# A change to a kernel

A Trainium2 kernel in raw Bass. Each change is traced through the code before it is run; then its result is given, and at the end why.

## The inputs

From the reference program:

~~~python
D_MODEL = 1024
BATCH = 1
SEQ = 512
DEPTH = 2
BLOCK = 128
NORM_EPS = 1e-6
SWA_WINDOW = 128
SWA_HEADS = 4
SWA_KV_HEADS = 2
SWA_HEAD_DIM = 64
CONV_WIDTH = 256
CONV_K = 3
MLA_HEADS = 4
MLA_Q_RANK = 256
MLA_KV_RANK = 128
MLA_NOPE_DIM = 64
MLA_ROPE_DIM = 32
MLA_V_DIM = 64
ROPE_THETA = 10000.0
SB_HEADS = 4
SB_HEAD_DIM = 64
GROUP_WIDTH = 256
N_GROUPS = 4
D_MIX = GROUP_WIDTH * N_GROUPS
A_Q = SWA_HEADS * SWA_HEAD_DIM
A_KV = SWA_KV_HEADS * SWA_HEAD_DIM
SB_W = SB_HEADS * SB_HEAD_DIM
IN_SIZES = (A_Q, A_KV, A_KV,
            CONV_WIDTH, CONV_WIDTH, CONV_WIDTH,
            MLA_Q_RANK, MLA_KV_RANK, MLA_ROPE_DIM,
            SB_W, SB_W, SB_W,
            D_MIX)
D_IN = int(sum(IN_SIZES))
SPLIT_IDX = [int(v) for v in np.cumsum(IN_SIZES)[:-1]]
GRID_W = 64
CTX_LEN = 256
HEAD_DIM = 64
ATTN_W = D_MODEL // 2
N_Q_HEADS = ATTN_W // HEAD_DIM
N_KV_HEADS = max(1, N_Q_HEADS // 4)
GQA_GROUP = N_Q_HEADS // N_KV_HEADS
KV_W = N_KV_HEADS * HEAD_DIM
Q0 = 0
def setup_inputs(seed=0):
    out = dict(first_inputs(seed))
    for name, value in second_inputs(seed + 1).items():
        if name != "x":
            out[name + "_2"] = value
    return out
def setup_inputs(seed=0):
    import zlib
    import numpy as np
    out = dict(_drawn_inputs(seed))
    spreads = {}
    factors = {'attn_sinks': 5.289,
     'conv_b': 8.0,
     'mla_q_norm': 5.051,
     'mla_kv_norm': 3.468,
     'ctx_2': 3.787,
     'g_pre_mix_2': 4.657,
     'g_post_mix_2': 4.634,
     'g_pre_ffn_2': 3.259,
     'g_post_ffn_2': 4.749,
     'g_q_2': 8.0,
     'g_k_2': 8.0,
     'b_hy_conv_2': 8.0,
     'hy_b1_2': 8.0,
     'hy_fr1_2': 8.0,
     'hy_b2_2': 7.226,
     'hy_fr2_2': 8.0,
     'b_ffn_conv_2': 8.0}
    for name, (base, spread) in spreads.items():
        noise = np.random.default_rng([zlib.crc32(name.encode()), seed]).standard_normal(out[name].shape)
        drawn = base * np.exp(spread * noise) if base else spread * noise
        out[name] = jnp.asarray(drawn.astype(out[name].dtype))
    for name, factor in factors.items():
        out[name] = (out[name] * factor).astype(out[name].dtype)
    return out
~~~

## The kernel

This version passes the check below. Parts that the changes do not touch are left out, as marked.

~~~python
from contextlib import ExitStack
import concourse.bass as bass
from concourse import mybir
from concourse.alu_op_type import AluOpType as ALU
F32 = mybir.dt.float32
I32 = mybir.dt.int32
F32R = mybir.dt.float32r
ACT = mybir.ActivationFunctionType
AX_X = mybir.AxisListType.X
P = 128
D = 1024
SBUF0 = 1152
# ... lines 13 to 16 left out
T = 512
NT = T // P
A_H, A_D = 4, 64
M_H, M_N, M_R = 4, 64, 32
M_K = M_N + M_R
AQ, AK, AV, CQ, CKV, DQ, DK, DV, BB, BC, BX, GATE = 0, 2, 3, 4, 6, 7, 9, 11, 13, 15, 17, 19
KRC = 27
NH = 28
R1 = 4
W1N = NH + KD
SLOT_TO_H = [AQ, AQ + 1, AK, AV, CQ, CQ + 1, CKV, KRC] + list(range(DQ, KRC))
RM, MODN = 2, 48
MODF, MODH = MODN // DEPTH, 16 // DEPTH
MODR = MODF + MODH
P_PRE, P_POST, P_GRP, P_CW, P_CB, P_GCQ, P_GCKV, P_SINK, NP1 = 0, 8, 16, 24, 30, 32, 34, 35, 39
C_ONES, C_ID, C_END = 0, 128, 804
C_NTRI, C_NONE, C_CAUS, C_PREV, C_SWAP, C_FREQ = 256, 384, 512, 640, 768, 800
C_BD, C_SW2, C_FD, C_END2 = 256, 384, 512, 768
R2 = 4
LC = 256
Q_H, KV_H, H_D = 8, 2, 64
FK = 22
W2N = 14 + KD + 2 * FK + FK
(P_GPM, P_GPOM, P_GPF, P_GPOF, P_GQ, P_GK, P_HCW, P_HCB, P_B1, P_FR1, P_B2, P_FR2, P_HB,
 P_FCW, P_FCB, P_W1, P_W2, P_W3, NP2) = (
    0, 8, 16, 24, 32, 33, 34, 52, 58, 59, 60, 61, 62, 64, 196, 240, 304, 368, 880)
FSTART = 1
INV_2PI = 0.15915494309189535
MAGIC = 12582912.0
TP_A, TP_B, TP_C = 6.28125, 0.0019340515136718750, 1.2556659146e-06
PI = 3.14159274
HALF_PI = 1.5707963267948966
class Link:
    def __init__(self, eng, sem, base):
        self.eng, self.sem, self.base, self.n = eng, sem, base, 0
    def __call__(self, ins):
        ins.then_inc(self.sem, 1)
        self.n += 1
        self.eng.wait_ge(self.sem, self.base + self.n)
LINK_DVE1 = 93
PER1 = dict(
    params=16, w_hi=W1N, w_lo_a=W1N, w_lo_b=W1N, x_squared=KD, x_summed=1, sum_read=8, rstd_ready=8, xs_ready=KD,
    xh_ready=KD, xl_a=4, xl_b=4, yh_ready=KD, yl_a=4, yl_b=4, mod_used=2 * MODN // DEPTH + MODH, mods_ready=2,
    acc_ready=36, acc0_free=18, acc1_free=18, lat_up=8, kr_ready=1, lat_squared=3, lat_summed=2, lat_ready=3,
    qc_in=4, kvc_in=4, swap_ready=5, rot_ready=5, kr_copied=4,
    vt_ready=6, vt_copied=6, sc_ready=32, negmax=32, p_exp=32, p_norm=32, pt_ready=32, pt_copied=32,
    o_ready=16, o_copied=16, z_ready=8, z_ln=8, sp_done=8, sp_summed=4, wz_ready=8, a_exp=8,
    sbo_ready=2, sbo_copied=2, conv_done=2, y_squared=8, y_summed=4, y_normed=8,
    gate_sig=8, gate_mul=8, y_ready=8, z_squared=KD, z_added=KD - 2, z_summed=1, zn_ready=KD // 2, x_updated_a=4, x_updated_b=4,
    link_act=32, link_dve=LINK_DVE1,
)
START = dict(x_updated_a=4, x_updated_b=4, sum_read=1, acc0_free=1, acc1_free=1, rot_ready=1, acc_ready=1, mod_used=1, z_added=1,
             w_lo_a=R1, w_lo_b=R1)
def counts2(blocks, queries_ctx):
    tiles = Q_H * blocks
    return dict(
        w2_hi=W2N, w2_lo_a=W2N, w2_lo_b=W2N, xh2=16, yh2=8, yl2_a=4, yl2_b=4, gt2=FK, gh2=FK,
        loaded2=16, loaded_f=48, tables_f=32, tables_h=32, md_ready=1, x2_squared=16, x2_summed=2, sum2_read=9, rstd2=9,
        xs2=16, xl2=16, acc2=80, acc2_0_free=40, acc2_1_free=40, down_used=20,
        hn_squared=5, hn_summed=5, hn_normed=5, turn_ready=5, hn_turned=5, v2_ready=1, v2_copied=1,
# ... lines 77 to 87 stand in the diff
    acc2="acc_ready", sc2="sc_ready", neg2="negmax", pe2="p_exp", pn2="p_norm", pt2="pt_ready", pc2="pt_copied",
    o2="o_ready", oc2="o_copied", x2_updated_a="x_updated_a", x2_updated_b="x_updated_b")
def base2(name):
    one = SHARED.get(name)
    return START2.get(name, 0) + (DEPTH * PER1[one] + START.get(one, 0) if one else 0)
def freed(j):
    if j < 14:
        return "acc2", j + 1
    if j < 22:
        return "acc2", 20 + (j - 14) + 1
    if j < 22 + 2 * FK:
        return "acc2", 28 + (j - 22) + 1
    d = j - 22 - 2 * FK
    return ("acc2", 72 + 4) if d == 10 else ("down_used", d + 1 if d < 10 else d)
def ends_in(c):
    return [d for d in range(FK - 2) if c * FK <= 8 * d + 7 < (c + 1) * FK]
LATENT_BANKS = (3, 4, 5, 3, 4, 5, 3, 4)
def tiles1():
    swa = [("a", h, i) for i in range(NT) for h in (0, 3, 2, 1)]
    return swa + [("m", h, i) for i in range(NT) for h in range(M_H)]
def mods_before(r):
    return 2 * min(r, 16) + min(max(r - 16, 0), MODH) + 2 * max(r - 16 - MODH, 0)
def slot_of_mod(i):
    return 22 + 2 * i + 1 if i < FK else 22 + 2 * FK + DOWN_MODS[i - FK]
DOWN_MODS = sorted(list(range(20)) + [2, 5, 8, 11, 14, 17])
def build(nc, x_in, ctx_in, pos, w1, mla_w, p1, consts, consts2, cond, wmod, modp, w2, p2, tables, tabs_c, rope2, out):
    with ExitStack() as ctx:
        def sb(name, col, n, dt=F32):
            return nc.alloc_sbuf_tensor_at(name, [P, n], dt, offset=SBUF0 + 4 * col)
        ps_t = ctx.enter_context(nc.psum_tensor("banks", [P, 8 * 512], F32))
        ps = [ps_t[:, i * 512:(i + 1) * 512] for i in range(8)]
        names = list(PER1)
        sm = {n: ctx.enter_context(nc.semaphore(n)) for n in names}
        w_landed = [ctx.enter_context(nc.semaphore(f"w_landed{s}")) for s in range(R1)]
        mod_landed = [ctx.enter_context(nc.semaphore(f"mod_landed{s}")) for s in range(RM)]
        PC, PX = counts2(LC // P, True), counts2(NT, False)
        for name in ("w2_hi", "w2_lo_a", "w2_lo_b"):
            PC[name] = W2N + 2
        sm2 = {n: sm[SHARED[n]] if n in SHARED else ctx.enter_context(nc.semaphore(n)) for n in PX}
        KV1 = ("kv_loaded", "kv_md", "kv_squared", "kv_summed", "kv_rstd", "kv_xs", "kv_xh", "kv_xl", "kv_acc", "kv_taken",
               "kv_ksq", "kv_ksum", "kv_krstd", "kv_tr", "kv_done", "kv_link")
        sk = {n: ctx.enter_context(nc.semaphore(n)) for n in KV1}
        tables_u = [ctx.enter_context(nc.semaphore(f"tables_u{i}")) for i in range(2)]
        conv_left = [ctx.enter_context(nc.semaphore(f"conv_left{i}")) for i in range(2)]
        ctx_loaded = ctx.enter_context(nc.semaphore("ctx_loaded"))
        x_loaded = [ctx.enter_context(nc.semaphore(f"x_loaded{i}")) for i in range(2)]
        par_loaded = ctx.enter_context(nc.semaphore("par_loaded"))
        masks_ready = ctx.enter_context(nc.semaphore("masks_ready"))
        consts_loaded = ctx.enter_context(nc.semaphore("consts_loaded"))
        cond_loaded = ctx.enter_context(nc.semaphore("cond_loaded"))
        waits_passed = ctx.enter_context(nc.semaphore("waits_passed"))
        small_set = ctx.enter_context(nc.semaphore("small_set"))
        rope_ready = ctx.enter_context(nc.semaphore("rope_ready"))
        link_rope = ctx.enter_context(nc.semaphore("link_rope"))
        sin_in = ctx.enter_context(nc.semaphore("sin_in"))
        out_written = ctx.enter_context(nc.semaphore("out_written"))
        x_t = sb("x_t", 0, 4096)
        xh_t, xl_t = sb("xh_t", 4096, 4096, F32R), sb("xl_t", 8192, 4096, F32R)
        xw_t = sb("xw_t", 4096, 8192)
        big = sb("big", 12288, 28 * 512)
# ... lines 148 to 169 left out
        sp_ts = [sb("sp_even", 30720, 2560), big[:, 0:2560]]
        a_t = big[:, 6656:9216]
# ... lines 172 to 178 left out
        H = [big[:, c * 512:(c + 1) * 512] for c in range(28)]
        Y = [y_t[:, c * 512:(c + 1) * 512] for c in range(KD)]
# ... lines 181 to 190 left out
        half_scratch = big[:, 5632:6656]
# ... lines 192 to 221 left out
        def view2(is_ctx):
# ... lines 223 to 226 left out
            return dict(
                L=n, B=b, X=cut(big, KD, 8192) if is_ctx else X, XH=cut(xh_t, KD), XL=cut(xl_t, KD), Y=cut(y_t, KD), PX=cut(big, 8),
                H=cut(big, 28), UC=cut(big, 6, 8 * n), GH=cut(gh_t, FK), GL=cut(gl_t, FK), AG=cut(prob_t, 2), AV=cut(prob_t, 2, 1024),
                SG=cut(v3_t, 2), Z=(cut(y_t, KD), cut(qh_t if is_ctx else xw_t, KD)),
                ZSQ=(cut(big, KD), cut(kh_t, KD) if is_ctx else cut(xw_t, KD, 4096)), HF=[big[:, 14 * n + i * 512:14 * n + (i + 1) * 512] for i in range(b)],
                HP=[big[:, 18 * n + i * 256:18 * n + (i + 1) * 256] for i in range(b)],
                HM=[big[:, 20 * n + i * 256:20 * n + (i + 1) * 256] for i in range(b)],
                DEC=[big[:, 22 * n + i * 512:22 * n + (i + 1) * 512] for i in range(b)],
                ZT=big[0:33, 26 * n:27 * n], HABS=big[:, 26 * n:26 * n + 256], H12=big[0:64, 27 * n:28 * n],
                FG=[big[:, 14 * n + i * 512:14 * n + (i + 1) * 512] for i in range(b)],
                UT=[big[:, 26 * n + i * 256:26 * n + (i + 1) * 256] for i in range(b)],
                PM=[big[:, 14 * n + i * 1024:14 * n + (i + 1) * 1024] for i in range(b // 2)],
                UM=[big[:, 18 * n + i * 1024:18 * n + (i + 1) * 1024] for i in range(b // 2)],
                CROSS=[big[:, 22 * n + i * 1024:22 * n + (i + 1) * 1024] for i in range(b // 2)],
                SPEC=[m_t[:, 2048 + i * 1024:3072 + i * 1024] for i in range(b // 2)],
                TC=[TABC[:, i * h:(i + 1) * h] for i in range(b)], TS=[TABS[:, i * h:(i + 1) * h] for i in range(b)],
# ... lines 243 to 248 left out
                tiles=[(i, j, half) for i in range(b) for j in range(4) for half in range(2)],
# ... lines 250 to 252 left out
        def parity(t, b, blocks):
            odd, k = divmod(b, blocks // 2)
            return t.rearrange("p (t e) -> p e t", e=2)[:, odd, k * P:(k + 1) * P]
# ... lines 256 to 263 left out
            def at2(name, i):
                if not is_ctx and l == 0 and name in ("w2_hi", "w2_lo_a", "w2_lo_b") and 1 <= i <= 4:
                    i -= 2
                if not is_ctx and name == "loaded2":
                    i -= 16
                i += base2(name)
                return sm2[name], i if is_ctx else l * PX[name] + PC[name] + i
# ... lines 271 to 311 left out
        def _(sp):
# ... lines 313 to 355 left out
            sp.dma_start(big[:, 8192:10240].rearrange("p (c t) -> p c t", c=KD), ctx_in.rearrange("c p t -> p c t")).then_inc(ctx_loaded, 16)
            def loads2(is_ctx, l):
# ... lines 358 to 360 left out
                n, b, layer = v["L"], v["B"], 0 if is_ctx else l
# ... lines 362 to 380 left out
                sp.dma_start(big[:, 22 * n:22 * n + 512 * b], tab[6][:, 0:512 * b]).then_inc(sm2["loaded_f"], 16)
# ... lines 382 to 430 left out
        def _(pe):
# ... lines 432 to 438 left out
            with pe.Fori(0, DEPTH) as l:
# ... lines 440 to 541 left out
                def half_product(j, part):
                    acc, hi, lo = ps[j % 2], WH[j % 2], WL[j % 2]
                    if part == 0:
# ... lines 545 to 640 left out
                pieces = [(j, part) for j in range(16, NH) for part in range(2)]
# ... lines 642 to 711 left out
            def run2(is_ctx, l):
# ... lines 713 to 715 left out
                n, B, Y2, PX2, TC, TS = v["L"], v["B"], v["Y"], v["PX"], v["TC"], v["TS"]
                tiles = v["tiles"]
# ... lines 718 to 777 left out
                def filter_out():
# ... lines 779 to 781 left out
                    for b in range(B):
# ... lines 783 to 789 left out
                def spectrum(f):
# ... lines 791 to 794 left out
                    for e in (1, 0):
                        bank, half = ps[6 + e], range(e * B // 2, (e + 1) * B // 2)
# ... lines 797 to 803 left out
                def values2():
                    pe.wait_ge(*at2("flt_decayed", B))
                    pe.wait_ge(*at2("acc2_0_free", 1))
                    pe.sem_inc(waits_passed, 1)
                    for b in range(B):
                        mm = pe.transpose(ps[4][:, b * P:(b + 1) * P], PX2[0][:, b * P:(b + 1) * P], ident)
                    mm.then_inc(sm2["v2_ready"], 1)
                def fourier_in():
# ... lines 812 to 815 left out
                    pe.wait_ge(*at2("spec_copied", B // 2))
                    for b in range(B):
                        bank = ps[4 + b]
                        for i in range(2):
                            mm = pe.matmul(bank[:, i * 256:(i + 1) * 256], parity(PX2[6 + i], b, B), cst[:, C_FD:C_FD + 256],
                                           start=True, stop=True)
                        mm.then_inc(sm2["four_ready"], 1)
                between = {1: [lambda: filter_layer(0)], 3: [lambda: filter_layer(1), lambda: head_sum(0)],
# ... lines 824 to 826 left out
                           9: ([lambda: spectrum(1)] if B > 2 else []) + [filter_norm, lambda: head_turn(1)],
# ... lines 828 to 862 left out
                pe.wait_ge(*at2("four_copied", B))
                sum_begin(6)
                for i in range(2):
                    for e in (1, 0):
                        dst, half = ps[(7, 2)[i]][:, 0:n // 2] if e else acc(14 + i, n // 2), range(e * B // 2, (e + 1) * B // 2)
# ... lines 868 to 874 left out
                pairs = len(tiles) // 2
                HALF = [slice(0, 64), slice(64, 128)]
                def scores(p):
                    b, j, _ = tiles[2 * p]
                    if p == 0:
# ... lines 880 to 882 left out
                        pe.wait_ge(*at2("four_copied", B))
                    else:
                        pe.wait_ge(*at2("pe2", 2 * p))
                    for c0 in range(0, v["W"], 512):
                        c1 = min(c0 + 512, v["W"])
                        for half, r in enumerate(HALF):
                            o = 1536 + 1024 * half
                            mm = pe.matmul(ps_t[:, o + c0:o + c1], PX2[2 + j][r, b * P:(b + 1) * P], v["K"][r, c0:c1], start=True, stop=True)
                            if c1 == v["W"]:
                                mm.then_inc(sm2["sc2"], 1)
                def probs_t(i):
                    half = i % 2
                    pe.wait_ge(*at2("pn2", i + 1))
                    if i >= 2:
                        pe.wait_ge(*at2("pc2", i - 1))
# ... lines 898 to 907 left out
                    mm.then_inc(sm2["pt2"], 1)
                def values_p(p):
                    pe.wait_ge(*at2("pc2", 2 * p + 2))
# ... lines 911 to 915 left out
                            mm = pe.matmul(ps[0][r, 0:P], v["V"][k][:, r], v["PT"][half][:, k * P:(k + 1) * P], start=k == 0, stop=k == KB - 1)
                    mm.then_inc(sm2["o2"], 1)
                def fourier_out():
                    pe.wait_ge(*at2("acc2_0_free", 8))
                    pe.wait_ge(*at2("acc2_1_free", 8))
                    for i in range(2):
                        dst = acc(16 + i)
                        for k in range(2):
                            mm = pe.matmul(dst, par2[:, NP2 + k * 256 + i * P:NP2 + k * 256 + (i + 1) * P], PX2[6 + k], start=k == 0, stop=k == 1)
                        mm.then_inc(sm2["acc2"], 1)
                for p in range(pairs + 2):
                    if p < pairs:
                        scores(p)
                    if p == 0:
                        fourier_out()
                    if 0 <= p - 1 < pairs:
                        probs_t(2 * p - 2)
                        probs_t(2 * p - 1)
                    if 0 <= p - 2 < pairs:
                        values_p(p - 2)
                pe.wait_ge(*at2("u_ready", 2))
                for b in range(B):
                    bank = ps[3 + b % 2]
                    pe.wait_ge(*at2("ut_copied", b - 1)) if b >= 2 else pe.wait_ge(*at2("pe2", len(tiles)))
                    for i in range(2):
                        mm = pe.transpose(bank[:, i * P:(i + 1) * P], parity(v["UC"][2 + i], b, B), ident)
                    mm.then_inc(sm2["ut_ready"], 1)
                pe.wait_ge(*at2("ut_copied", B))
                for f in range(B // 2):
                    for e in (1, 0):
                        bank, half = ((ps[5], ps[6]), (ps[7], ps[2]))[f][e], range(e * B // 2, (e + 1) * B // 2)
                        for b in half:
                            pe.matmul(bank[:, 0:256], TC[b][:, f * P:(f + 1) * P], v["UT"][b], start=b == half[0], stop=b == half[-1])
                        for b in half:
                            mm = pe.matmul(bank[:, 256:512], TS[b][:, f * P:(f + 1) * P], v["UT"][b], start=b == half[0], stop=b == half[-1])
                        if e:
                            mm.then_inc(sm2["us_ready"], 1)
                    mm.then_inc(sm2["us_ready"], 1)
                pe.wait_ge(*at2("oc2", len(tiles) // 2))
                pe.wait_ge(tables_u[0 if is_ctx else 1], 32 if is_ctx else l * 32 + 32)
                accs = ps[0][:, 0:n], ps[1][:, 0:n]
                def high_pair(chunks):
                    for k in chunks:
                        pe.wait_ge(*at2("yh2", k + 1))
                        for q, dst in enumerate(accs):
                            pe.matmul(dst, WH[q][:, k * P:(k + 1) * P], v["XH"][k], start=k == 0, stop=False)
                            pe.matmul(dst, WL[q][:, k * P:(k + 1) * P], v["XH"][k], start=False, stop=False)
                def low_one(q, chunks):
                    for k in chunks:
                        pe.wait_ge(*at2(("yl2_a", "yl2_b")[k % 2], k // 2 + 1))
                        mm = pe.matmul(accs[q], WH[q][:, k * P:(k + 1) * P], v["XL"][k], start=False, stop=k == KD - 1)
                    return mm
                pe.wait_ge(*at2("acc2_0_free", 9))
                pe.wait_ge(*at2("acc2_1_free", 9))
                pe.wait_ge(*at2("w2_hi", 16))
                pe.wait_ge(*at2("w2_lo_a", 16))
                pe.wait_ge(*at2("w2_lo_b", 16))
                high_pair(range(6))
                outs = [(ps[3 + i][:, 0:n // 2], ps[5 + i][:, 0:n // 2]) for i in range(2)]
                for f in range(B // 2):
# ... lines 976 to 983 stand in the diff
                            pe.matmul(dst, v["UM"][f][:, o:o + P], v["IC"][f][:, cols], start=f == 0, stop=False)
                            mm = pe.matmul(dst, v["UM"][f][:, o + 256:o + 256 + P], v["IS"][f][:, cols], start=False, stop=f == B // 2 - 1)
                        if f == B // 2 - 1:
                            mm.then_inc(sm2["acc2"], 1)
                def z_sum(which):
                    sum_begin((6, 8)[which])
                    pe.wait_ge(*at2("z2_added", (KD - 2) * (which + 1)))
                    pe.matmul(ps[2][:, 0:n], ones, v["ZSQ"][which][0], start=True, stop=False)
                    pe.wait_ge(*at2("z2_squared", KD * (which + 1)))
                    pe.matmul(ps[2][:, 0:n], ones, v["ZSQ"][which][KD - 1], start=False, stop=True).then_inc(sm2["z2_summed"], 1)
                    if not (is_ctx and which):
                        fill(4 if is_ctx else 7)
                low_one(0, (1, 3, 5))
                low_one(1, (1, 3, 5))
                high_pair(range(6, KD))
                for q in range(2):
                    low_one(q, range(6, KD)).then_inc(sm2["acc2"], 1)
                for c in range(2, KD):
                    product3(20 + c, 14 + c)
                z_sum(0)
                sum_begin(7)
                for c in range(KD):
                    pe.wait_ge(*at2("x2_squared", 8 + c + 1))
                    mm = pe.matmul(ps[2][:, 0:n], ones, v["H"][c], start=c == 0, stop=c == KD - 1)
                mm.then_inc(sm2["x2_summed"], 1)
                fill(3 if is_ctx else 6)
                product_pair(28, 22, lambda k: at2("xh2", 8 + k + 1), lambda k: at2("xl2", 8 + k + 1))
                banks = (0, 1, 4, 5)
                for q in range(2, 4):
                    product3(28 + q, 22 + q, ps[banks[q]][:, 0:n])
                with pe.Fori(1, FK // 2) as g:
                    for q in range(4):
                        def later(name, i, step):
                            sem, val = at2(name, i)
                            pe.wait_ge(sem, g * step + val)
                        i, hi, lo, xh, xl = 28 + q, WH[q % 2], WL[q % 2], v["XH"], v["XL"]
                        later(f"acc2_{i % 2}_free", i // 2 - 1, 2)
                        later("w2_hi", 22 + q + 1, 4)
                        dst = ps[banks[q]][:, 0:n]
                        for k in range(KD):
                            pe.matmul(dst, hi[:, k * P:(k + 1) * P], xh[k], start=k == 0, stop=False)
                        later("w2_lo_a", 22 + q + 1, 4)
                        later("w2_lo_b", 22 + q + 1, 4)
                        for k in range(KD):
                            pe.matmul(dst, lo[:, k * P:(k + 1) * P], xh[k], start=False, stop=False)
                        for k in range(KD):
                            mm = pe.matmul(dst, hi[:, k * P:(k + 1) * P], xl[k], start=False, stop=k == KD - 1)
                        mm.then_inc(sm2["acc2"], 1)
                for c in range(KD):
                    dst = acc(72 + c)
                    k = 0
                    while k < FK:
                        t = c * FK + k
                        j, m = 22 + 2 * FK + t // 8, min(8 - t % 8, FK - k)
                        hi, lo = WH[j % 2], WL[j % 2]
                        if t % 8 == 0:
                            pe.wait_ge(*at2("w2_hi", j + 1))
                        for u in range(m):
                            o = (t % 8 + u) * P
# ... lines 1043 to 1067 left out
        def _(act):
# ... lines 1069 to 1251 left out
            def run2(is_ctx, l):
# ... lines 1253 to 1255 left out
                n, B, tiles, per = v["L"], v["B"], v["tiles"], PC if is_ctx else PX
# ... lines 1257 to 1353 left out
                def odd_copy(waits, src, dst):
                    act.wait_ge(*at2(*waits))
                    nc.scalar.activation(dst, src, ACT.Copy).then_inc(sm2["odd_copied"], 1)
# ... lines 1357 to 1359 left out
                between = {1: [lambda: filter_sin(0)], 2: [lambda: head_square(0)],
# ... lines 1361 to 1363 left out
                           7: [lambda: odd_copy(("spec_ready", 1), ps[7][:], v["SPEC"][0][:, 512:1024]), lambda: head_rstd(3)], 8: [lambda: head_rstd(4)],
                           9: [lambda: odd_copy(("spec_ready", 3), ps[7][:], v["SPEC"][1][:, 512:1024])] if B > 2 else []}
# ... lines 1366 to 1380 left out
                for i in range(2):
                    odd_copy(("four_ready", B + 1 + i), ps[(7, 2)[i]][:, 0:n // 2], v["PX"][6 + i][:, n // 2:n])
                for p in range(len(tiles) // 2 + 1):
                    if p < len(tiles) // 2:
                        for i in (2 * p, 2 * p + 1):
                            half = i % 2
                            act.wait_ge(*at2("neg2", i + 1))
                            if i >= 2:
                                act.wait_ge(*at2("pt2", i - 1))
                            nc.scalar.activation(v["PR"][half][:, 0:v["W"]], ps_t[:, 1536 + 1024 * half:1536 + 1024 * half + v["W"]], ACT.Exp,
                                                 bias=st_t[:, 32 + i:33 + i], accum_out=st_t[:, 64 + i:65 + i]).then_inc(sm2["pe2"], 1)
                    if p == 0:
                        take(16, v["Y"][4])
                    if p >= 1:
                        for t in (2 * p - 2, 2 * p - 1):
                            half = t % 2
                            act.wait_ge(*at2("pt2", t + 1))
# ... lines 1398 to 1400 left out
                            nc.scalar.activation(v["PT"][half][:, 0:w], ps[(7, 1)[half]][:, 0:w], ACT.Copy).then_inc(sm2["pc2"], 1)
                act.wait_ge(*at2("oc2", len(tiles) // 2))
                act.wait_ge(*at2("acc2_1_free", 9))
                for c in range(KD):
                    if c in (3, 4) and c - 3 < B // 2:
                        odd_copy(("us_ready", 2 * (c - 3) + 1), ps[(6, 2)[c - 3]][:], v["CROSS"][c - 3][:, 0:512])
                    if c >= 6:
                        act.wait_ge(*at2("hy_out", c - 5))
# ... lines 1409 to 1458 left out
        def _(dve):
# ... lines 1460 to 1480 left out
            for l in range(DEPTH):
# ... lines 1482 to 1484 left out
                def w_low(j):
                    dve.wait_ge(*at("w_hi", j + 1))
                    nc.vector.tensor_tensor(WL[j % 2][:, 512:1024], RING[j % R1][:, 512:1024], WH[j % 2][:, 512:1024].bitcast(F32),
                                            ALU.subtract).then_inc(sm["w_lo_b"], 1)
# ... lines 1489 to 1497 left out
                def x_low(sem_hi, sem_lo, src):
                    for c in range(1, KD, 2):
                        dve.wait_ge(*at(sem_hi, c + 1))
                        nc.vector.tensor_tensor(XL[c], src[c], XH[c].bitcast(F32), ALU.subtract).then_inc(sm[sem_lo], 1)
# ... lines 1502 to 1625 left out
                def y_low(c):
                    dve.wait_ge(*at("yh_ready", c + 1))
                    nc.vector.tensor_tensor(XL[c], Y[c], XH[c].bitcast(F32), ALU.subtract).then_inc(sm["yl_b"], 1)
# ... lines 1629 to 1714 left out
            def run2(is_ctx, l):
# ... lines 1716 to 1718 left out
                n, B, tiles, per = v["L"], v["B"], v["tiles"], PC if is_ctx else PX
# ... lines 1720 to 1736 left out
                def x_low(j):
                    dve.wait_ge(*after_ctx("w2_hi", W2N + j + 1))
                    nc.vector.tensor_tensor(WL[j][:, 512:1024], RING2[(W2N + j) % R2][:, 512:1024], WH[j][:, 512:1024].bitcast(F32),
                                            ALU.subtract).then_inc(sm2["w2_lo_b"], 1)
                def x_early(c):
# ... lines 1742 to 1745 left out
                    elif c in (5, 6):
                        for i in range(4 * c - 20, 4 * c - 16):
                            dve.wait_ge(*at_x("xh2", i + 1))
                            nc.vector.scalar_tensor_tensor(XL[i], HX[i], mdx[:, i:i + 1], XH[i].bitcast(F32), ALU.add, ALU.subtract).then_inc(sm2["xl2"], 1)
# ... lines 1750 to 1758 left out
                def kv_xl():
                    for c in range(KD):
                        dve.wait_ge(sk["kv_xh"], c + 1)
                        nc.vector.scalar_tensor_tensor(XNL[c], XN[c], md[:, SH1 + c:SH1 + c + 1], XNH[c].bitcast(F32),
                                                       ALU.add, ALU.subtract).then_inc(sk["kv_xl"], 1)
                def kv_low(j):
                    dve.wait_ge(*after_ctx("w2_hi", KV_AT + j + 1))
                    nc.vector.tensor_tensor(WL[j][:, 512:1024], RING2[(KV_AT + j) % R2][:, 512:1024], WH[j][:, 512:1024].bitcast(F32),
                                            ALU.subtract).then_inc(sm2["w2_lo_b"], 1)
# ... lines 1768 to 1772 left out
                def pre_norm(which, r, g, shift):
# ... lines 1774 to 1776 left out
                    for c in range(KD):
                        dve.wait_ge(*at2("xh2", 8 * which + c + 1))
                        nc.vector.scalar_tensor_tensor(v["XL"][c], v["H"][c], md[:, shift + c:shift + c + 1], v["XH"][c].bitcast(F32),
                                                       ALU.add, ALU.subtract).then_inc(sm2["xl2"], 1)
                def w_low(j):
                    dve.wait_ge(*at2("w2_hi", j + 1))
                    nc.vector.tensor_tensor(WL[j % 2][:, 512:1024], slot2(j)[:, 512:1024], WH[j % 2][:, 512:1024].bitcast(F32),
                                            ALU.subtract).then_inc(sm2["w2_lo_b"], 1)
# ... lines 1785 to 1806 left out
                def filter_decay():
                    for b in range(B):
                        dve.wait_ge(*at2("flt_h", b + 1))
                        nc.vector.tensor_tensor(v["HF"][b], ps[4 + b][:], v["DEC"][b], ALU.mult).then_inc(sm2["flt_decayed"], 1)
                    dve.wait_ge(*at2("flt_decayed", B))
                    for b in range(B):
                        nc.vector.tensor_tensor(v["HP"][b], v["HF"][b][:, 0:256], v["HF"][b][:, 256:512], ALU.add)
                        ins = nc.vector.tensor_tensor(v["HM"][b], v["HF"][b][:, 0:256], v["HF"][b][:, 256:512], ALU.subtract)
                    ins.then_inc(sm2["flt_sums"], 1)
                def filter_abs():
                    nc.vector.tensor_reduce(v["HABS"], big[:, 14 * n:14 * n + 512 * B].rearrange("p (g c) -> p c g", c=256), AX_X, ALU.add,
# ... lines 1818 to 1822 left out
                def spectrum(f):
                    dve.wait_ge(*at2("spec_ready", 2 * f + 2))
                    dve.wait_ge(*at2("odd_copied", f + 1))
                    odd = v["SPEC"][f][:, 512:1024]
                    nc.vector.tensor_tensor(v["SPEC"][f][:, 0:512], ps[6][:], odd, ALU.add)
                    nc.vector.tensor_tensor(odd, ps[6][:], odd, ALU.subtract).then_inc(sm2["spec_copied"], 1)
                def fourier(i):
                    dve.wait_ge(*at2("acc2", 14 + i + 1))
                    dve.wait_ge(*at2("odd_copied", B // 2 + i + 1))
                    even, odd = ps[i][:, 0:n // 2], v["PX"][6 + i][:, n // 2:n]
                    nc.vector.tensor_tensor(v["PX"][6 + i][:, 0:n // 2], even, odd, ALU.add)
                    nc.vector.tensor_tensor(odd, even, odd, ALU.subtract).then_inc(sm2[f"acc2_{i}_free"], 1)
# ... lines 1835 to 1850 left out
                def four_copy():
                    for b in range(B):
# ... lines 1853 to 1860 left out
                between = {1: [lambda: filter_arg(0)], 3: [lambda: filter_arg(1)], 4: [lambda: head_norm(0)],
                           5: [filter_decay, lambda: head_norm(1)], 6: [values2, lambda: head_norm(2)],
                           7: [lambda: spectrum(0), filter_abs, lambda: head_norm(3)], 8: [lambda: head_turn(0), lambda: head_norm(4)],
                           9: ([lambda: spectrum(1)] if B > 2 else []) + [filter_inv, lambda: head_turn(1)], 10: [lambda: head_turn(2)], 11: [four_copy, lambda: head_turn(3)],
                           12: [lambda: head_turn(4)]}
                if first:
                    between.update({1: [kv_xs, kv_xl], 2: [lambda: kv_low(0), all_gains, lambda: filter_arg(0)],
                                    3: [lambda: kv_low(1), lambda: w_low(4), lambda: w_low(5), lambda: filter_arg(1)],
                                    4: [kv_keep, lambda: head_norm(0)]})
                for j in range(14):
                    if j in (1, 3, 5, 7):
                        take(j, v["PX"][j])
                    if j >= 8:
                        conv_sides(j, (P_HCW + j - 8, P_HCW + 12 + j - 8), j - 8, v["UC"][j - 8])
                    if not (first and j in (2, 3)):
                        w_low(j + 2)
                    for step in between.get(j, []):
                        step()
                for i in range(2):
                    nc.vector.tensor_tensor(v["UC"][2 + i], v["UC"][2 + i], v["UC"][4 + i], ALU.mult).then_inc(sm2["u_ready"], 1)
                fourier(0)
                fourier(1)
                pairs = len(tiles) // 2
                def row_max(i):
                    dve.wait_ge(*at2("sc2", i + 1))
                    o = 1536 + 1024 * (i % 2)
                    nc.vector.tensor_reduce(st_t[:, 32 + i:33 + i], ps_t[:, o:o + v["W"]], AX_X, ALU.max, negate=True).then_inc(sm2["neg2"], 1)
                def probs(i):
                    dve.wait_ge(*at2("pe2", i + 1))
                    link(nc.vector.reciprocal(st_t[:, 96 + i:97 + i], st_t[:, 64 + i:65 + i]))
                    pr = v["PR"][i % 2][:, 0:v["W"]]
                    nc.vector.tensor_scalar(pr, pr, st_t[:, 96 + i:97 + i], None, ALU.mult).then_inc(sm2["pn2"], 1)
                def turned_tail(i):
                    half, p = i % 2, i // 2
                    dve.wait_ge(*at2("pt2", 2 * p + 2))
                    if p >= 1:
                        dve.wait_ge(*at2("o2", p))
                    nc.vector.tensor_copy(v["PT"][half][:, 512:v["W"]], ps[2][:, 256 * half:256 * half + v["W"] - 512]).then_inc(sm2["pd2"], 1)
                def outs(p):
                    b, j, _ = tiles[2 * p]
                    dve.wait_ge(*at2("o2", p + 1))
                    nc.vector.tensor_copy(v["Y"][j][:, b * P:(b + 1) * P], ps[0][:, 0:P]).then_inc(sm2["oc2"], 1)
                for p in range(pairs + 2):
                    if p < pairs:
                        row_max(2 * p)
                        row_max(2 * p + 1)
                        probs(2 * p)
                    if 0 <= p - 1 < pairs and v["W"] > 512:
                        turned_tail(2 * p - 2)
                        turned_tail(2 * p - 1)
                    if p < pairs:
                        probs(2 * p + 1)
                    if p == 0:
                        take(17, v["Y"][5])
                    if 0 <= p - 2 < pairs:
                        outs(p - 2)
                def y_low(c):
                    dve.wait_ge(*at2("yh2", c + 1))
                    nc.vector.tensor_tensor(v["XL"][c], v["Y"][c], v["XH"][c].bitcast(F32), ALU.subtract).then_inc(sm2["yl2_b"], 1)
                for b in range(B):
                    dve.wait_ge(*at2("ut_ready", b + 1))
# ... lines 1922 to 1928 stand in the diff
                    pm, um, cross, sp = (two(t, 0, 512) for t in (v["PM"][f], v["UM"][f], v["CROSS"][f], v["SPEC"][f]))
                    nc.vector.tensor_tensor(v["PM"][f][:, 0:512], even[:], odd, ALU.add)
                    link(nc.vector.tensor_tensor(v["PM"][f][:, 512:1024], even[:], odd, ALU.subtract))
                    nc.vector.tensor_tensor(um, pm, sp, ALU.mult)
                    nc.vector.tensor_tensor(cross[:, :, 0:256], pm[:, :, 0:256], sp[:, :, 256:512], ALU.mult)
                    link(nc.vector.tensor_tensor(cross[:, :, 256:512], pm[:, :, 256:512], sp[:, :, 0:256], ALU.mult))
                    w = pm
                    nc.vector.tensor_tensor(w[:, :, 0:256], um[:, :, 0:256], um[:, :, 256:512], ALU.subtract)
                    link(nc.vector.tensor_tensor(w[:, :, 256:512], cross[:, :, 0:256], cross[:, :, 256:512], ALU.add))
                    nc.vector.tensor_tensor(v["UM"][f][:, 0:512], v["PM"][f][:, 0:512], v["PM"][f][:, 512:1024], ALU.add)
                    nc.vector.tensor_tensor(v["UM"][f][:, 512:1024], v["PM"][f][:, 0:512], v["PM"][f][:, 512:1024], ALU.subtract).then_inc(sm2["us_done"], 1)
                for c in (1, 3, 5):
                    y_low(c)
                for i in range(2):
                    y = v["Y"][6 + i]
                    turned = y.rearrange("p (t e) -> p e t", e=2)
                    dve.wait_ge(*at2("acc2", 19 + i))
                    nc.vector.scalar_tensor_tensor(turned[:, 0, :], ps[3 + i][:, 0:n // 2], ninv[:, i:i + 1], turned[:, 0, :], ALU.mult, ALU.add)
                    nc.vector.scalar_tensor_tensor(turned[:, 1, :], ps[5 + i][:, 0:n // 2], ninv[:, i:i + 1], turned[:, 1, :], ALU.mult, ALU.add).then_inc(sm2[f"acc2_{i}_free"], 1)
                    dve.wait_ge(*at2(f"acc2_{i}_free", 10))
                    nc.vector.tensor_tensor(y, y, v["UC"][i], ALU.mult).then_inc(sm2["hy_out"], 1)
                y_low(7)
                def z_take(which, c):
                    i, g = (20, 72)[which] + c, (GA1, GA2)[which] + c
                    dve.wait_ge(*at2("z2_squared", 8 * which + c + 1))
                    nc.vector.tensor_scalar(v["Z"][which][c], ps[i % 2][:, 0:n], md[:, g:g + 1], None, ALU.mult).then_inc(sm2[f"acc2_{i % 2}_free"], 1)
                def z_norm(which, r, i_end):
                    dve.wait_ge(*at2("rstd2", r + 1))
                    for b in range(2):
                        dve.wait_ge(*at2(f"acc2_{b}_free", i_end // 2))
                    z, x = v["Z"][which], v["X"]
                    dst = XN if is_ctx and which else x
                    for i in range(KD // 2):
                        pair, r = bass.broadcast_tensor_aps(two((y_t, qh_t if is_ctx else xw_t)[which], i, n), one_of(v["RSTD"][0], n))
                        nc.vector.tensor_tensor(pair, pair, r, ALU.mult).then_inc(sm2["zn2"], 1)
                        dve.wait_ge(*at2("zn2", 4 * which + i + 1))
                        nc.vector.tensor_tensor(dst[2 * i], x[2 * i], z[2 * i], ALU.add).then_inc(sm2["x2_updated_a"], 1)
                        nc.vector.tensor_tensor(dst[2 * i + 1], x[2 * i + 1], z[2 * i + 1], ALU.add).then_inc(sm2["x2_updated_b"], 1)
                for c in range(KD):
                    z_take(0, c)
                    w_low(14 + c + 2)
                z_norm(0, 6, 28)
                dve.wait_ge(*at2("x2_updated_a", 4))
                dve.wait_ge(*at2("x2_updated_b", 4))
                pre_norm(1, 7, G2, SH2)
                def conv_up(t):
                    p = t // 2
                    dst, c, bank = (v["AG"] if t % 2 == 0 else v["AV"])[p % 2], p + FK * (t % 2), ps[(0, 1, 4, 5)[t % 4]]
                    dve.wait_ge(*at2("conv_mid", 6 + t + 1))
                    nc.vector.scalar_tensor_tensor(dst[:, 1:n], bank[:, 0:n - 1], p2c(P_FCW + c), dst[:, 1:n],
                                                   ALU.mult, ALU.add).then_inc(conv_left[0 if is_ctx else 1], 1)
                    dve.wait_ge(conv_left[0 if is_ctx else 1], t + 1 if is_ctx else l * 2 * FK + t + 1)
                    nc.vector.scalar_tensor_tensor(dst[:, 0:n - 1], bank[:, 1:n], p2c(P_FCW + 4 * FK + c), dst[:, 0:n - 1],
                                                   ALU.mult, ALU.add).then_inc(sm2["conv2"], 1)
                    dve.wait_ge(*at2("conv2", 6 + t + 1))
                    dve.sem_inc(sm2[f"acc2_{t % 2}_free"], 1)
                def gate_products(p):
                    sg = v["SG"][p % 2]
                    dve.wait_ge(*at2("gate_sig2", p + 1))
                    nc.vector.tensor_tensor(sg, sg, v["AG"][p % 2], ALU.mult).then_inc(sm2["gate_mul2"], 1)
                    dve.wait_ge(*at2("gate_mul2", p + 1))
                    nc.vector.tensor_tensor(sg, sg, v["AV"][p % 2], ALU.mult).then_inc(sm2["gt2"], 1)
                def gate_low(p):
                    dve.wait_ge(*at2("gh2", p + 1))
                    nc.vector.tensor_tensor(v["GL"][p], v["SG"][p % 2], v["GH"][p].bitcast(F32), ALU.subtract).then_inc(sm2["g_ready"], 1)
# ... lines 1994 to 2036 left out
        def _(pool):
            for name in START2:
                pool.sem_inc(sm2[name], START2[name])
            with pool.Fori(0, DEPTH) as l:
                def at(name, i):
                    return sm[name], l * PER1[name] + i + START.get(name, 0)
                def w_low(j):
                    pool.wait_ge(*at("w_hi", j + 1))
                    pool.tensor_tensor(WL[j % 2][:, 0:512], RING[j % R1][:, 0:512], WH[j % 2][:, 0:512].bitcast(F32),
                                       ALU.subtract).then_inc(sm["w_lo_a"], 1)
                def x_low(sem_hi, sem_lo, src):
                    for c in range(0, KD, 2):
                        pool.wait_ge(*at(sem_hi, c + 1))
                        pool.tensor_tensor(XL[c], src[c], XH[c].bitcast(F32), ALU.subtract).then_inc(sm[sem_lo], 1)
# ... lines 2051 to 2064 left out
            def run2(is_ctx, l):
                at2, landed2, slot2 = at2_of(is_ctx, l)
                v = view2(is_ctx)
                n, B = v["L"], v["B"]
                def w_low(j):
                    pool.wait_ge(*at2("w2_hi", j + 1))
                    pool.tensor_tensor(WL[j % 2][:, 0:512], slot2(j)[:, 0:512], WH[j % 2][:, 0:512].bitcast(F32),
                                       ALU.subtract).then_inc(sm2["w2_lo_a"], 1)
                def y_low(c):
                    pool.wait_ge(*at2("yh2", c + 1))
                    pool.tensor_tensor(v["XL"][c], v["Y"][c], v["XH"][c].bitcast(F32), ALU.subtract).then_inc(sm2["yl2_a"], 1)
                if not is_ctx and l:
                    pool.wait_ge(*at2("x2_updated_b", 0))
                for j in range(16):
                    if j == 4 and not is_ctx and l == 0:
                        for q in range(2):
                            pool.wait_ge(*after_ctx("w2_hi", KV_AT + q + 1))
                            pool.tensor_tensor(WL[q][:, 0:512], RING2[(KV_AT + q) % R2][:, 0:512], WH[q][:, 0:512].bitcast(F32),
                                               ALU.subtract).then_inc(sm2["w2_lo_a"], 1)
# ... lines 2084 to 2096 left out
                with pool.Fori(0, FK // 2) as g:
                    for q in range(4):
                        sem, val = at2("w2_hi", 24 + q + 1)
                        pool.wait_ge(sem, g * 4 + val)
                        pool.tensor_tensor(WL[q % 2][:, 0:512], slot2(24 + q)[:, 0:512], WH[q % 2][:, 0:512].bitcast(F32),
                                           ALU.subtract).then_inc(sm2["w2_lo_a"], 1)
# ... lines 2103 to 2231 left out
~~~

## The check

Each version is built for the chip and then run in the instruction-level simulator with its race detector on. The run must end, and the outputs must be finite and agree with the reference within bounds. A version can fail by a data race, a semaphore race, a deadlock, NaN or inf, wrong values, a read of memory that it has not written, or a refusal by the build. The simulator fills memory that was never written with NaN and refuses most reads of bytes that still belong to an earlier tile.

## Change 1, to the kernel above

~~~diff
--- before.py
+++ after.py
@@ -77,11 +77,11 @@
         flt_in=2, flt_arg=2, flt_sin=2, flt_h=blocks, flt_decayed=blocks, flt_sums=1, flt_abs=1, flt_norm=1,
         flt_inv=1, spec_ready=blocks, spec_copied=blocks // 2, four_ready=blocks + 2, four_copied=blocks,
         conv_mid=50, conv2=50, u_ready=2, ut_ready=blocks, ut_copied=blocks, us_ready=blocks, odd_copied=blocks + 2,
-        us_done=blocks // 2, hy_out=2, sc2=tiles, neg2=tiles, pe2=tiles, pn2=tiles, pt2=tiles, pc2=tiles,
+        us_done=2, hy_out=2, sc2=tiles, neg2=tiles, pe2=tiles, pn2=tiles, pt2=tiles, pc2=tiles,
         pd2=0 if queries_ctx else tiles, o2=tiles // 2, oc2=tiles // 2, z2_squared=16, z2_added=12, z2_summed=2, zn2=8, x2_updated_a=8, x2_updated_b=8,
         gate_sig2=FK, gate_mul2=FK, g_ready=FK, link2_dve=LINK_DVE2[queries_ctx],
     )
-LINK_DVE2 = {True: 51, False: 70}
+LINK_DVE2 = {True: 3 + 51, False: 70}
 START2 = dict(g_ready=2, z2_added=1)
 SHARED = dict(
     w2_hi="w_hi", w2_lo_a="w_lo_a", w2_lo_b="w_lo_b", xh2="xh_ready", yh2="yh_ready", yl2_a="yl_a", yl2_b="yl_b",
@@ -976,8 +976,11 @@
                     if f == B // 2 - 1:
                         low_one(0, (0, 2, 4))
                         low_one(1, (0, 2, 4))
-                    pe.wait_ge(*at2("us_done", f + 1))
+                    if not is_ctx:
+                        pe.wait_ge(*at2("us_done", f + 1))
                     for i in range(2):
+                        if is_ctx:
+                            pe.wait_ge(*at2("us_done", i + 1))
                         for e, dst in enumerate(outs[i]):
                             cols = slice(e * n // 2, (e + 1) * n // 2)
                             o = 512 * e + i * P
@@ -1922,7 +1925,31 @@
                     nc.vector.tensor_copy(v["UT"][b], ps[3 + b % 2][:, 0:256]).then_inc(sm2["ut_copied"], 1)
                 for i in range(2):
                     link(nc.vector.tensor_scalar(v["Y"][6 + i], v["UC"][2 + i], p2c(P_HB + i), None, ALU.mult))
-                for f in range(B // 2):
+                UX = big[:, 6144:7168]
+                def mirrored_half(i):
+                    def part(t):
+                        return t.rearrange("p (e g c) -> p e g c", e=2, g=2)[:, :, :, i * P:(i + 1) * P]
+                    def side(t):
+                        return t.rearrange("p (g c) -> p g c", g=2)[:, :, i * P:(i + 1) * P]
+                    pm_t, um_t, cross_t = v["PM"][0], v["UM"][0], v["CROSS"][0]
+                    even, odd = side(ps[5][:]), side(cross_t[:, 0:512])
+                    pm, um, sp = part(pm_t), part(um_t), part(v["SPEC"][0])
+                    cross = part(UX)
+                    nc.vector.tensor_tensor(side(pm_t[:, 0:512]), even, odd, ALU.add)
+                    link(nc.vector.tensor_tensor(side(pm_t[:, 512:1024]), even, odd, ALU.subtract))
+                    nc.vector.tensor_tensor(um, pm, sp, ALU.mult)
+                    nc.vector.tensor_tensor(cross[:, :, 0, :], pm[:, :, 0, :], sp[:, :, 1, :], ALU.mult)
+                    link(nc.vector.tensor_tensor(cross[:, :, 1, :], pm[:, :, 1, :], sp[:, :, 0, :], ALU.mult))
+                    nc.vector.tensor_tensor(pm[:, :, 0, :], um[:, :, 0, :], um[:, :, 1, :], ALU.subtract)
+                    link(nc.vector.tensor_tensor(pm[:, :, 1, :], cross[:, :, 0, :], cross[:, :, 1, :], ALU.add))
+                    nc.vector.tensor_tensor(side(um_t[:, 0:512]), side(pm_t[:, 0:512]), side(pm_t[:, 512:1024]), ALU.add)
+                    nc.vector.tensor_tensor(side(um_t[:, 512:1024]), side(pm_t[:, 0:512]), side(pm_t[:, 512:1024]), ALU.subtract).then_inc(sm2["us_done"], 1)
+                if is_ctx:
+                    dve.wait_ge(*at2("us_ready", 2))
+                    dve.wait_ge(*at2("odd_copied", B // 2 + 2 + 1))
+                    mirrored_half(0)
+                    mirrored_half(1)
+                for f in range(0 if is_ctx else B // 2):
                     dve.wait_ge(*at2("us_ready", 2 * f + 2))
                     dve.wait_ge(*at2("odd_copied", B // 2 + 2 + f + 1))
                     even, odd = (ps[5], ps[7])[f], v["CROSS"][f][:, 0:512]
~~~

### Trace

1. The hunks, in diff order.
 - `counts2`: `us_done=blocks // 2` becomes `us_done=2`. Semaphore `us_done`.
 - `LINK_DVE2[True]`: 51 becomes 54. Semaphore `link2_dve`.
 - PE, inverse transform: the context pass waits for `us_done` i+1 inside `for i in range(2)`. It touches `UM`, `outs[i]`, banks 3 to 6.
 - DVE: new view `UX = big[:, 6144:7168]` and `mirrored_half(i)`, called for i = 0 and 1 in the context pass. It touches bank 5, `CROSS[0]`, `PM[0]`, `UM[0]`, `SPEC[0]`, `UX`.
 - DVE: the old f loop runs `range(0 if is_ctx else B // 2)`.

2. Count of `us_done`. In the context pass `blocks = LC // P = 2`, so the old value was 1. `mirrored_half` now increments twice, and 2 is declared. In the x pass `blocks = NT = 4`, so the old value was 2, and the loop still increments for f = 0 and 1. `at2` for x adds `l * PX[name] + PC[name]`, so l = 0 waits for 2+1 and 2+2, and l = 1 for 4+1 and 4+2. Context increments give 1, 2; x gives 3, 4, then 5, 6. These agree.

3. Count of links. The old body has three `link(...)` per f, and the context pass had B // 2 = 1 trip: three links. `mirrored_half` has three links (the `ALU.subtract` into `pm_t[:, 512:1024]`, the second cross product, the add into `pm[:, :, 1, :]`). Two calls give six, three more than before. 51 + 3 = 54, as declared. x keeps 2 × 3 and 70.

4. Shapes and arithmetic. `part` splits 1024 columns as e=2, g=2, c=256 and takes 128 columns of each c. `side` splits 512 as g=2, c=256. For i = 0, `part` covers columns 0:128, 256:384, 512:640, 768:896; for i = 1, each shifted by 128. Old `um - um`, `cross + cross`, and sum and difference of the two e halves are reproduced term by term: `cross` g=0 is pm g=0 times sp g=1, and g=1 is pm g=1 times sp g=0. The values are the same for each half. Operands are F32 with at most three free dimensions, and only one input of each instruction lies in PSUM (`even`), which the Trainium skill permits.

5. Who owns `UX`? With n = 256: `PM` 3584:4608, `UM` 4608:5632, `CROSS[0]` 5632:6656, `UT` 26n, that is 6656:7168. So `UX` overlaps the upper half of `CROSS[0]`, unused in the new body, and both `UT` blocks. Is PE still reading `UT`? PE's `us_ready` matmuls for f = 0 are e = 1, incrementing to 1, then e = 0, incrementing to 2. DVE does `dve.wait_ge(*at2("us_ready", 2))` before the first half, and no later context matmul printed reads `UT`. `UX` is written on both g columns before `cross[:, :, 1, :]` is read, behind a link. The odd spectrum sits in 5632:6144, outside `UX`. `X` starts at 8192. The locations of `IC` and `IS` are in left-out lines, so nothing is concluded from them.

6. Same-engine order in DVE. The pm write is linked before um reads it; the cross products are linked before they are read; the new pm is linked before the final sum. The last instruction of half 0 has an increment but no DVE wait. Half 1 next reads bank 5 and odd columns 128:256 and 384:512, and writes pm columns of half 1. None of these are bytes that half 0's last instruction writes. Half 1's um columns are also separate. This closes by the column lists of step 4.

7. Does PE read unfinished `UM`? For i = 0 it reads `o:o + P` and `o + 256:o + 256 + P` with o = 512e: columns 0:128, 256:384, 512:640, 768:896. Those are precisely the half 0 columns, final once `us_done` is 1. For i = 1 they are the half 1 columns, behind `us_done` 2. The reads are covered while DVE rewrites half 1.

8. What does PE write once `us_done` reaches 1? `outs = [(ps[3 + i][:, 0:n // 2], ps[5 + i][:, 0:n // 2]) ...]`. For i = 0: e = 0 goes to `ps[3][:, 0:128]`, e = 1 goes to `ps[5][:, 0:128]` with `start=f == 0`, hence start=True. In DVE, `mirrored_half(1)` begins after the increment of half 0 and executes `even = side(ps[5][:])`, reading columns 128:256 and 384:512 of bank 5, in two instructions (add, subtract).

9. Is something ordering these two? PE's waits before that write are `acc2_0_free` 9, `acc2_1_free` 9, the `w2_*` 16, `yh2` up to 6, the `yl2_a` waits of `low_one(0, (0, 2, 4))`, then `us_done` 1. `yl2_a` comes from Pool and `yh2` from the activation side; the DVE `y_low` for 1, 3, 5 comes after both halves but is awaited by PE only after this block. None needs `mirrored_half(1)` to have read. Previously `us_done` 1 came after every read of bank 5. Now PE may write bank 5 while DVE reads it.

10. Does the disjoint column range save it? PE takes 0:128, DVE takes 128:256 and 384:512, all 128 partitions. Half 0 read 0:128 before its increment, so no value is overwritten. But the Trainium skill's PSUM page says that a TensorE write and a VectorE read of one bank and quadrant at the same time raise a collision whether or not the columns are disjoint, and the guard must be by bank. Its zero region for a start matmul is also the whole 2 KiB bank. So the pair is a bank conflict with no semaphore between.

11. The other banks. For i = 1 PE writes banks 4 and 6 after `us_done` 2. Bank 6 was read by the activation copy that DVE awaited through `odd_copied`; bank 3 and 4 held `UT` transposes, copied before `ut_copied` B. These are ordered. No count is short, so no hang appears.

12. Weighing. Counts, `UX`, `UM` columns and arithmetic hold. The one exposed place is bank 5: PE's `outs[0][1]` against `mirrored_half(1)`'s reads. Whether they coincide in time depends on how late PE arrives, but nothing orders them. The forecast is a race by PSUM bank; a pass remains possible only if the detection looks at bytes or actual overlap alone.

Verdict before the run: it fails with a data race (chance of passing: 23 in 100).

### Result

The version failed with a data race.

~~~text
PsumBankConflict: PSUM bank conflict (core 0): PE WRITE(banks) and the earlier DVE READ(banks) both use PSUM bank 5, partitions 0-31, and nothing orders them: the earlier instruction is DVE instruction #1080 and engine PE is only synchronized with DVE instructions through #1078.
Prior Instruction I-16057 : DVE TensorTensor out=[dt.float32@big_53_set+4224:[[14336, 128], [256, 2], [1, 128]]] in=[dt.float32@banks_set+2688:[[4096, 128], [256, 2], [1, 128]], dt.float32@big_53_set+5760:[[14336, 128], [256, 2], [1, 128]]] op=AluOpType.subtract  update:S[link2_dve]++1
Current Instruction I-4212 :  PE Matmult out=[dt.float32@banks_set+2560:[[4096, 128], [1, 128]]] in=[dt.float32@qh_t_55_set+384:[[2048, 128], [1, 128]], dt.float32@big_53_set+5120:[[14336, 128], [1, 128]]] start_tensor_calc=True stop_tensor_calc=False tile_size=(128, 128) tile_position=(0, 0) 
~~~

## Trying a fix

Steps 8 to 10 found this: PE I-4212 writes bank 5 after `us_done` 1, unordered with DVE #1080, `mirrored_half(1)`'s subtract. The first output pair must avoid bank 5 in the context pass; swapping banks 5 and 6 there keeps the half-by-half start.

~~~diff
--- before.py
+++ after.py
@@ -972,5 +972,5 @@
                 pe.wait_ge(*at2("w2_lo_b", 16))
                 high_pair(range(6))
-                outs = [(ps[3 + i][:, 0:n // 2], ps[5 + i][:, 0:n // 2]) for i in range(2)]
+                outs = [(ps[3 + i][:, 0:n // 2], ps[6 - i if is_ctx else 5 + i][:, 0:n // 2]) for i in range(2)]
                 for f in range(B // 2):
                     if f == B // 2 - 1:
@@ -1972,5 +1972,5 @@
                     dve.wait_ge(*at2("acc2", 19 + i))
                     nc.vector.scalar_tensor_tensor(turned[:, 0, :], ps[3 + i][:, 0:n // 2], ninv[:, i:i + 1], turned[:, 0, :], ALU.mult, ALU.add)
-                    nc.vector.scalar_tensor_tensor(turned[:, 1, :], ps[5 + i][:, 0:n // 2], ninv[:, i:i + 1], turned[:, 1, :], ALU.mult, ALU.add).then_inc(sm2[f"acc2_{i}_free"], 1)
+                    nc.vector.scalar_tensor_tensor(turned[:, 1, :], ps[6 - i if is_ctx else 5 + i][:, 0:n // 2], ninv[:, i:i + 1], turned[:, 1, :], ALU.mult, ALU.add).then_inc(sm2[f"acc2_{i}_free"], 1)
                     dve.wait_ge(*at2(f"acc2_{i}_free", 10))
                     nc.vector.tensor_tensor(y, y, v["UC"][i], ALU.mult).then_inc(sm2["hy_out"], 1)
~~~

Bank 6 is free once `odd_copied` has been awaited by DVE, before `us_done` 1; bank 5 is written only after `us_done` 2, behind both halves' reads. The DVE reader takes the same swapped banks, and no count changes. The remaining risk is a left-out wait on `us_done` or a left-out user of `UX`'s columns, hidden by the first fault; a pass is likelier. Chance of passing: 84 in 100.

The patched version passed the check.

The run confirms that swapping banks 5 and 6 in the context pass, for writer and reader alike, clears the check; the patched version was not run on a chip. The patch cures the fault and gives up no part of the change: PE still starts on `us_done` 1. Another place to mend is PE's e loop, holding back only the first pair's e = 1 matmuls until `us_done` 2, which would give up some overlap (not run).

## Why change 1 failed

The rule that decides the case is in the message and in the Trainium skill's PSUM page: a TensorE write and a VectorE read of one bank and quadrant at the same time collide, even at disjoint columns, and the check asks that something orders the two. Before the change the context pass had one `us_done` increment, after every DVE read of the bank, and after its `us_ready` matmuls PE wrote nothing there until it had passed that count. A chip could raise `PSUM_COLLISION` and return wrong reads when the two overlap (not run).

The trace in hindsight. The forecast of the trace was right. Steps 8 to 10 decided it. Step 9's list of PE's waits is incomplete: it leaves out `oc2` and `tables_u`. Neither is incremented by `mirrored_half(1)`, so the finding stands. Its remark that `yh2` comes from the activation side rests on left-out lines. Step 12's open doubt, whether the checker judges by bytes or by actual overlap, is settled: it judges by bank and by ordering. The counts of steps 2 and 3 (2 increments, 54 links) hold on recount, and the patched version keeps both.

To carry over. When one completion signal is split into halves by column, list every PSUM bank that the later half still reads or writes, and check that a consumer on another engine, released by the first signal, does not access those banks in the same 32-partition quadrant, even at other columns, unless another wait orders it after the later half's accesses.
